# A change to a kernel

A Trainium2 kernel in Tile. Each change is traced through the code before it is run; then its result is given, and at the end why.

## The inputs

From the reference program:

~~~python
D_MODEL = 1024
BATCH = 1
SEQ = 512
DEPTH = 2
MIX_WIDTH = D_MODEL
CONV_CH = MIX_WIDTH // 2
CONV_GROUPS = 8
CONV_K = 31
DIFF_WIDTH = MIX_WIDTH - CONV_CH
HEAD_DIM = 64
N_DIFF_HEADS = DIFF_WIDTH // (2 * HEAD_DIM)
D_FF = 2816
NUM_BUCKETS = 32
MAX_DISTANCE = 128
BLOCK_Q = 128
EPS = 1e-6
IN_COLS = 2 * CONV_CH + 3 * DIFF_WIDTH
kernel_name = "hybrid_conformer_conv_diffattn_macaron"
_drawn_inputs = setup_inputs
def setup_inputs(seed: int = 0) -> dict:
    key = jax.random.key(seed)
    ks = jax.random.split(key, 24)
    f32 = jnp.float32
    def nrm(k, shape, scale):
        return jax.random.normal(k, shape, f32) * scale
    def gain(k, shape):
        return 1.0 + 0.02 * jax.random.normal(k, shape, f32)
    L = DEPTH
    return {
        "x": jax.random.normal(ks[0], (BATCH, SEQ, D_MODEL), f32),
        "rel_bias": nrm(ks[1], (NUM_BUCKETS, N_DIFF_HEADS), 0.5),
        "ffn1_norm": gain(ks[2], (L, D_MODEL)),
        "ffn1_w_gate": nrm(ks[3], (L, D_MODEL, D_FF), D_MODEL ** -0.5),
        "ffn1_w_up": nrm(ks[4], (L, D_MODEL, D_FF), D_MODEL ** -0.5),
        "ffn1_w_down": nrm(ks[5], (L, D_FF, D_MODEL), D_FF ** -0.5),
        "mix_norm": gain(ks[6], (L, D_MODEL)),
        "w_in": nrm(ks[7], (L, D_MODEL, IN_COLS), D_MODEL ** -0.5),
        "conv_w": nrm(ks[8], (L, CONV_K, CONV_CH), CONV_K ** -0.5),
        "conv_b": nrm(ks[9], (L, CONV_CH), 0.02),
        "conv_norm": gain(ks[10], (L, CONV_CH)),
        "q_norm": gain(ks[11], (L, HEAD_DIM)),
        "k_norm": gain(ks[12], (L, HEAD_DIM)),
        "lambda_q1": nrm(ks[13], (L, HEAD_DIM), 0.1),
        "lambda_k1": nrm(ks[14], (L, HEAD_DIM), 0.1),
        "lambda_q2": nrm(ks[15], (L, HEAD_DIM), 0.1),
        "lambda_k2": nrm(ks[16], (L, HEAD_DIM), 0.1),
        "subln_norm": gain(ks[17], (L, 2 * HEAD_DIM)),
        "w_out": nrm(ks[18], (L, MIX_WIDTH, D_MODEL), MIX_WIDTH ** -0.5),
        "ffn2_norm": gain(ks[19], (L, D_MODEL)),
        "ffn2_w_gate": nrm(ks[20], (L, D_MODEL, D_FF), D_MODEL ** -0.5),
        "ffn2_w_up": nrm(ks[21], (L, D_MODEL, D_FF), D_MODEL ** -0.5),
        "ffn2_w_down": nrm(ks[22], (L, D_FF, D_MODEL), D_FF ** -0.5),
    }
def setup_inputs(seed=0):
    import zlib
    import numpy as np
    out = dict(_drawn_inputs(seed))
    spreads = {}
    factors = {'ffn1_norm': 4.381,
     'conv_norm': 16.654,
     'q_norm': 5.292,
     'k_norm': 6.567,
     'lambda_q1': 2.735,
     'subln_norm': 15.885,
     'ffn2_norm': 6.408}
    for name, (base, spread) in spreads.items():
        noise = np.random.default_rng([zlib.crc32(name.encode()), seed]).standard_normal(out[name].shape)
        drawn = base * np.exp(spread * noise) if base else spread * noise
        out[name] = __import__('jax').numpy.asarray(drawn.astype(out[name].dtype))
    for name, factor in factors.items():
        out[name] = (out[name] * factor).astype(out[name].dtype)
    return out
~~~

## The kernel

This version passes the check below. Parts that the changes do not touch are left out, as marked.

~~~python
import math
from contextlib import ExitStack
import numpy as np
import concourse.bass as bass
import concourse.tile as tile
from concourse import mybir
from concourse._compat import with_exitstack
from concourse.masks import make_identity
F32 = mybir.dt.float32
F32R = mybir.dt.float32r
I32 = mybir.dt.int32
AF = mybir.ActivationFunctionType
ALU = mybir.AluOpType
AX = mybir.AxisListType
P = 128
DEPTH = 2
SEQ = 512
DM = 1024
KT = DM // P
NT = SEQ // P
DFF = 2816
FT = DFF // P
HALF = FT // 2
CC = 512
CT = CC // P
TAPS = 31
PAD = TAPS - 1
HEADS = 4
HD = 64
VD = 2 * HD
NBUCKET = 32
MAXDIST = 128
EPS = 1e-6
MASK = -1e30
RLEN = 640
STATS_AT = 5
IDLE = 9
HS = SEQ // 2
PARTS = ((0, 5, 0), (5, 8, 3), (13, 9, 3))
PLAIN = PARTS[0][1]
PIN = False
SPACE = 392
POOL_TAPS = (TAPS, 0, 0, 10)
_COLS = [
# ... lines 45 to 47 left out
_AT, NPAR = {}, 0
# ... lines 49 to 51 left out
def lambda_init(layer):
    return 0.8 - 0.6 * math.exp(-0.3 * layer)
@with_exitstack
def trunk(ctx: ExitStack, tc: tile.TileContext, xt, par, lamv, relb, onehot,
          gu1, dn1, wag, wqkv, wout, gu2, dn2, out):
    nc = tc.nc
    V, S, G, T = nc.vector, nc.scalar, nc.gpsimd, nc.tensor
    const = ctx.enter_context(tc.tile_pool(name="const", bufs=1))
    small = ctx.enter_context(tc.tile_pool(name="small", bufs=2))
    act = ctx.enter_context(tc.tile_pool(name="act", bufs=1))
    wp = ctx.enter_context(tc.tile_pool(name="wp", bufs=1))
    tmp = ctx.enter_context(tc.tile_pool(name="tmp", bufs=2))
    psum = ctx.enter_context(tc.tile_pool(name="psum", bufs=1, space=bass.MemoryType.PSUM))
    dram = ctx.enter_context(tc.tile_pool(name="dram", bufs=1, space=bass.MemoryType.DRAM))
    def f32(ap):
        return ap.bitcast(F32)
    BANKS = {"mm": 2, "sc": 2, "po": 2, "tp": 1, "y": 1}
    def bank(tag, name):
        return psum.tile([P, 512], F32, tag=tag, name=name, bufs=BANKS[tag])
    RING = {"wraw": 5, "whi": 4, "wlo": 4, "wraw2": 1, "whi2": 2, "wlo2": 2}
    def ring(tag, n=1024):
        dt = F32 if "raw" in tag else F32R
        return wp.tile([P, n], dt, tag=tag, name=tag, bufs=RING[tag])
    def parts_of(raw, hi, lo, eng=None, first=False, pin=False):
        if first:
            V.tensor_scalar(hi, raw, 1.0, None, op0=ALU.mult)
        else:
            S.activation(hi, raw, AF.Copy)
        low = (eng or V).tensor_tensor(out=lo, in0=raw, in1=f32(hi), op=ALU.subtract)
        if pin:
            tc.keep_in_program_order(low)
    def chunk(src, eng=None, pin=False):
        raw, hi, lo = ring("wraw"), ring("whi"), ring("wlo")
        nc.sync.dma_start(raw, src)
        parts_of(raw, hi, lo, eng, pin=pin)
        return hi, lo
    def by_halves(src):
        raw, got = ring("wraw"), []
        nc.sync.dma_start(raw, src)
        for h in (slice(0, 512), slice(512, 1024)):
            got.append((ring("whi2", 512), ring("wlo2", 512)))
            parts_of(raw[:, h], *got[-1])
        return got
    def gather(src, blocks, eng=None):
        raw, hi, lo = ring("wraw"), ring("whi"), ring("wlo")
# ... lines 97 to 106 left out
        return hi, lo
    def mm3(ps, w, x, start, stop, pin=False):
        (wh, wl), (xh, xl) = w, x
        first = T.matmul(ps, wh, xh, start=start, stop=False)
        if pin:
            tc.keep_in_program_order(first)
        T.matmul(ps, wh, xl, start=False, stop=False)
        T.matmul(ps, wl, xh, start=False, stop=stop)
    x = act.tile([P, KT, SEQ], F32, tag="x", name="x")
    acth = act.tile([P, KT, SEQ], F32R, tag="acth", name="acth")
    actl = act.tile([P, KT, SEQ], F32R, tag="actl", name="actl")
    pars = []
    for l in range(DEPTH):
        pt = const.tile([P, NPAR], F32, tag=f"par{l}", name=f"par{l}")
# ... lines 121 to 123 left out
    ones_r = const.tile([P, P + SPACE], F32R, tag="ones_r", name="ones_r")[:, :P]
    V.memset(f32(ones_r), 1.0)
    tc.keep_in_program_order(S.activation(const.tile([P, 1], F32, tag="warm", name="warm"), f32(ones_r[:, :1]), AF.Copy))
    ps = bank("tp", "ps_idle")
    for n in range(IDLE):
        mm = T.matmul(ps, ones_r, ones_r.unsqueeze(1).broadcast_to([P, NT, P]), start=True, stop=True)
# ... lines 130 to 134 left out
        for n, (raw, hi, lo) in enumerate(lead):
# ... lines 136 to 140 left out
    ident = const.tile([P, P], F32, tag="ident", name="ident")
    make_identity(nc, ident)
    ones = const.tile([P, P], F32, tag="ones", name="ones")
    G.memset(ones, 1.0)
    mhalf = const.tile([P, 16], F32, tag="mhalf", name="mhalf")
    G.memset(mhalf, -0.5)
    def col(l, name, i=0):
        c = _AT[name] + i
        return pars[l][:, c : c + 1]
    def rsqrt(v, n, use=""):
        y = small.tile([P, n], F32, tag=f"rs_y{n}{use}", name="rs_y")
        G.tensor_tensor(y, v, mhalf[:, :n], op=ALU.pow)
        return y
    def rows_rstd(s, dim, use="", pin=False):
        ps = bank("y", "ps_rows")
        for j in range(NT):
            mm = T.transpose(ps[:, j * P : (j + 1) * P], s[:, j * P : (j + 1) * P], ident)
            if pin:
                tc.keep_in_program_order(mm)
        v = small.tile([P, NT], F32, tag=f"rowv{use}", name="rowv")
        V.tensor_reduce(v, ps.rearrange("p (j c) -> p j c", j=NT), axis=AX.X, op=ALU.add)
        V.tensor_scalar(v, v, 1.0 / dim, EPS, op0=ALU.mult, op1=ALU.add)
        return rsqrt(v, NT, use), v
    def spread(rc, tag, pin=False):
        ps = bank("y", "ps_spread")
        for j in range(NT):
            mm = T.transpose(ps[:, j * P : (j + 1) * P], rc[:, j : j + 1].broadcast_to([P, P]), ident)
            if pin:
                tc.keep_in_program_order(mm)
        r = act.tile([P, SEQ], F32, tag=tag, name=tag)
        S.activation(r, ps, AF.Copy)
        return r
    class Prep:
        def __init__(self, l, gain):
            self.l, self.gain = l, gain
            self.hi, self.lo = acth, actl
            self.s = tmp.tile([P, SEQ], F32, tag="ssum", name="ssum", bufs=1)
        def tile(self, k, squares=True):
            g = col(self.l, self.gain, k)
            S.activation(self.hi[:, k, :], x[:, k, :], AF.Copy, scale=g)
            V.scalar_tensor_tensor(
                self.lo[:, k, :], x[:, k, :], g, f32(self.hi[:, k, :]), op0=ALU.mult, op1=ALU.subtract
            )
            if squares:
                self.squares(k)
        def squares(self, k, pin=False):
            sq = self.s if k == 0 else tmp.tile([P, SEQ], F32, tag="sq", name="sq")
            square = S.activation(sq, x[:, k, :], AF.Square)
            if pin:
                tc.keep_in_program_order(square)
            if k > 0:
                (V if pin else G).tensor_tensor(self.s, self.s, sq, op=ALU.add)
        def __getitem__(self, k):
            return self.hi[:, k, :], self.lo[:, k, :]
    def wpart(w, b, n=P):
        if isinstance(w, list):
            w, b = w[b // 4], b % 4
        return w[0][:, b * n : (b + 1) * n], w[1][:, b * n : (b + 1) * n]
    def products(pr, w, ps, i, at=None, amid=None):
        got = None
        for k in range(KT):
            if k == at:
                got = amid()
            mm3(ps, wpart(w[i], k), pr[k], k == 0, k == KT - 1, pin=at is not None and k in (0, at))
        return got
    def lead_products(pr, w, ps):
        for k in range(KT):
            for n in range(2):
                for i in range(2):
                    mm3(ps[n][i], wpart(w[n][i], k), pr[k], k == 0, k == KT - 1)
        for k in range(KT):
            pr.squares(k, pin=True)
    def first_products(pr, w, ps, early=False):
        if not early:
            rc, v = rows_rstd(pr.s, DM)
# ... lines 216 to 226 left out
        return rc, v, r
    def turn_tag(turn):
        return ("sc", "po", "mm")[turn % 3]
    def pair_banks(turn):
        tag = turn_tag(turn)
        return [bank(tag, "ps_pair") for _ in range(2)]
    class Halves:
        def __init__(self, fp, pr, r):
            self.th = fp.tile([P, 3, KT // 2, HS], F32R, tag="th", name="th")
            self.tl = fp.tile([P, 3, KT // 2, HS], F32R, tag="tl", name="tl")
            self.whole = []
            free = [f"{t}{n}" for t in ("hh", "hl") for n in range(5, 9)]
            a, b = slice(0, HS), slice(HS, SEQ)
            ht = fp.tile([P, 2, 3, HS], F32, tag="ht", name="ht")
            for j in range(KT // 2):
                for k in (j, j + KT // 2):
                    h = fp.tile([P, SEQ], F32, tag=free.pop(), name="hn")
                    V.scalar_tensor_tensor(h, x[:, k, :], col(pr.l, pr.gain, k), r, op0=ALU.mult, op1=ALU.mult)
                    self.whole.append((k, h))
                (_, ha), (_, hb) = self.whole[-2:]
                t = ht[:, j % 2]
                V.tensor_tensor(t[:, 1], hb[:, b], ha[:, b], op=ALU.subtract)
                V.tensor_tensor(ha[:, b], ha[:, a], ha[:, b], op=ALU.subtract)
                V.scalar_tensor_tensor(t[:, 0], ha[:, b], -1.0, hb[:, b], op0=ALU.mult, op1=ALU.subtract)
                V.scalar_tensor_tensor(t[:, 2], t[:, 0], -1.0, hb[:, a], op0=ALU.mult, op1=ALU.subtract)
                S.activation(self.th[:, :, j, :], t, AF.Copy)
                V.tensor_tensor(self.tl[:, :, j, :], t, f32(self.th[:, :, j, :]), op=ALU.subtract)
        def settle(self):
            for k, h in self.whole:
                S.activation(acth[:, k, :], h, AF.Copy)
                V.tensor_tensor(actl[:, k, :], h, f32(acth[:, k, :]), op=ALU.subtract)
        def get(self, name):
            if name[0] == "t" and name != "t1":
                n = int(name[1]) - 2
                return lambda j: (self.th[:, n, j, :], self.tl[:, n, j, :])
            k0, c = {"b11": (0, 0), "t1": (0, HS), "b21": (KT // 2, 0), "b22": (KT // 2, HS)}[name]
            return lambda j: (acth[:, k0 + j, c : c + HS], actl[:, k0 + j, c : c + HS])
    def pinned(ins, pin=PIN):
        if pin:
            tc.keep_in_program_order(ins)
        return ins
    def halves_of(t):
        return t[:, :HS], t[:, HS:]
    def by_two(t):
        return t.rearrange("p (n c) -> p n c", n=2)
    class Unit:
        WIDE = {"A": ("", 1024), "B": ("", 1024), "C": ("", 1024), "D": ("2", 512)}
        def __init__(self, fp, turn):
            self.fp, self.turn = fp, turn
            self.parts, self.raw, self.cols = {}, {}, {}
        def sums(self, u1, u2, g1, g2, d, m0, m1):
            G.tensor_tensor(d, g1, u1, op=ALU.add)
            G.tensor_tensor(u1, u1, u2, op=ALU.add)
            G.tensor_tensor(m0, u1, g1, op=ALU.add)
            G.tensor_tensor(m1, m0, g2, op=ALU.add)
        def hi(self, k, pin=PIN):
            tag, n = self.WIDE[k]
            hi, lo = ring("whi" + tag, n), ring("wlo" + tag, n)
            self.parts[k] = hi, lo
            pinned(S.activation(hi[:, : self.cols[k]], self.raw[k][:, : self.cols[k]], AF.Copy), pin)
        def lo(self, k, pin=PIN):
            (hi, lo), c = self.parts[k], self.cols[k]
            pinned(V.tensor_tensor(out=lo[:, :c], in0=self.raw[k][:, :c], in1=f32(hi[:, :c]), op=ALU.subtract), pin)
        def w(self, k, b):
            c = slice(b * P, (b + 1) * P)
            return self.parts[k][0][:, c], self.parts[k][1][:, c]
        def product(self, ps, todo, first=False):
            for n, ((wh, wl), (xh, xl)) in enumerate(todo):
                for i, (l, r) in enumerate(((wh, xh), (wh, xl), (wl, xh))):
                    mm = T.matmul(ps, l, r, start=first and i == n == 0, stop=False, skip_group_check=True)
                    if i == n == 0:
                        tc.keep_in_program_order(mm)
        def go(self, ps, wt, xt, first=False):
            self.product(ps, [(self.weights(wt, j), self.feats(xt, j)) for j in range(self.steps)], first)
        def begin(self):
            self.banks = pair_banks(self.turn)
            self.a, self.d = halves_of(self.banks[0])
            self.b, self.c = halves_of(self.banks[1])
            self.keep = self.fp.tile([P, 4, HS], F32, tag="gn", name="keep", bufs=2)
        def body(self, nxt, prev, prev2):
# ... lines 307 to 321 left out
            pinned(S.activation(self.keep[:, :2], by_two(self.banks[0]), AF.Copy))
            if prev:
                prev.finish(0)
            if nxt and self.early_free:
                nxt.lo("B")
            if prev:
                prev.finish(1)
            if nxt:
                nxt.hi("D")
                nxt.lo("D")
            if prev:
                prev.finish(2)
            self.go(self.b, "g2", "b21")
            self.middle()
            if nxt:
                nxt.hi("C")
            if prev2:
                prev2.extras()
            self.go(self.c, "all", "b22")
            self.go(self.a, "g1u2u1", "t2")
            pinned(S.activation(self.keep[:, 2], self.a, AF.Copy))
            self.close()
            if nxt:
                nxt.lo("C")
                if not self.early_free:
                    nxt.hi("B")
                    nxt.lo("B")
        early_free = True
        def early(self):
            pass
        def middle(self):
            pass
        def finish(self, n):
            pass
        def extras(self):
            pass
    class GateUp(Unit):
        steps = KT // 2
        def __init__(self, fp, turn, halves, g, u, n, gated):
            super().__init__(fp, turn)
            self.halves, self.src, self.n, self.gated = halves, (g, u), n, gated
        def load(self):
            u, g = ring("wraw"), ring("wraw")
            nc.sync.dma_start(u, self.src[1])
            nc.sync.dma_start(g, self.src[0])
            d, more = ring("wraw2", 512), ring("wraw")
            h = slice(0, 512), slice(512, 1024)
            self.sums(u[:, h[0]], u[:, h[1]], g[:, h[0]], g[:, h[1]], d, more[:, h[0]], more[:, h[1]])
            self.raw = {"A": u, "B": g, "C": more, "D": d}
            self.cols = {k: n for k, (_, n) in self.WIDE.items()}
        AT = {"u2u1": ("A", 0), "u2": ("A", 4), "g1": ("B", 0), "g2": ("B", 4), "g1u2u1": ("C", 0), "all": ("C", 4),
              "g1u1": ("D", 0)}
        def weights(self, wt, j):
            k, b = self.AT[wt]
            return self.w(k, b + j)
        def feats(self, xt, j):
            return self.halves.get(xt)(j)
        def close(self):
            g, two = self.keep[:, 0::2], by_two(self.banks[1])
            pinned(V.tensor_tensor(two, two, g, op=ALU.add))
            pinned(S.activation(g, two, AF.Silu))
        def rest(self):
            a, d, keep, us = self.a, self.d, self.keep, by_two(self.banks[0])
            self.go(a, "g1u1", "t3")
            pinned(V.tensor_tensor(d, a, keep[:, 3], op=ALU.add))
            pinned(V.tensor_tensor(a, a, keep[:, 1], op=ALU.add))
            pinned(V.scalar_tensor_tensor(us, us, -1.0, keep[:, 0::2], op0=ALU.mult, op1=ALU.mult))
        def finish(self, n):
            self.gated.add(self.n, self.banks[0], n)
        def extras(self):
            self.gated.combine(self.n, self.banks[0])
    class Down(Unit):
        def __init__(self, fp, turn, dn, m0, many, pairs, q, h, after, last):
            super().__init__(fp, turn)
            self.dn, self.m0, self.many, self.steps, self.q, self.h = dn, m0, many, pairs, q, h
            self.after, self.last = after, last
            self.early_free = q > 0
        def load(self):
            A, B = 2 * self.q, 2 * self.q + 1
            whole, over, J = min(self.many, 8), max(self.many - 8, 0), self.steps * P
            def pull(raw, at, m, k, end):
                while k < end:
                    half, f = divmod(self.m0 + k, HALF)
                    b, w = m * HALF + f, 1
                    while (b + w) % 8 and k + w < end and f + w < HALF:
                        w += 1
                    c = b % 8
                    nc.sync.dma_start(raw[:, at : at + w * P], self.dn[half, b // 8][:, c * P : (c + w) * P])
                    at, k = at + w * P, k + w
            u, g, d = ring("wraw"), ring("wraw"), ring("wraw2", 512)
            pull(u, 0, B, 0, whole)
            pull(g, 0, A, 0, whole)
            more = ring("wraw")
            at = {"D": J, "C": 2 * J}
            raw = {"D": d, "C": more}
            where = ("D", "D") if J + 2 * over * P <= 512 else ("D", "C")
            self.ninth = []
            for n, m in enumerate((A, B)):
                k = where[n]
                self.ninth.append((k, at[k] // P))
                pull(raw[k], at[k], m, whole, self.many)
                at[k] += over * P
            def odd_even(t):
                t = t[:, : 2 * J].rearrange("p (j e c) -> p e j c", e=2, c=P)
                return t[:, 0], t[:, 1]
            def row(t, n):
                return t[:, n * J : (n + 1) * J].rearrange("p (j c) -> p j c", c=P)
            self.sums(*odd_even(u), *odd_even(g), row(d, 0), row(more, 0), row(more, 1))
            self.raw = {"A": u, "B": g, "C": more, "D": d}
            self.cols = {"A": whole * P, "B": whole * P, **at}
        def weights(self, wt, j):
            k, b = {"u2u1": ("A", 2 * j), "u2": ("A", 2 * j + 1), "g1": ("B", 2 * j), "g2": ("B", 2 * j + 1),
                    "g1u2u1": ("C", j), "all": ("C", self.steps + j), "g1u1": ("D", j)}[wt]
            return self.w(k, b)
        def feats(self, xt, j):
            return self.h.get(xt, j)
        def plain(self, ps, n, first=False):
            if 2 * self.steps == self.many:
                return
            w = [
                self.w("BA"[n], k) if k < 8 else self.w(*self.ninth[n])
                for k in range(2 * self.steps, self.many)
            ]
            self.product(ps, zip(w, self.h.hh[2 * self.steps :]), first)
        def spare(self):
            if 2 * self.steps < self.many:
                self.ps = bank(("tp", "y")[self.q % 2], "ps_d")
                self.plain(self.ps, 1, first=True)
        def early(self):
            if self.early_free:
                self.spare()
        def middle(self):
            if self.early_free and not self.last:
                self.plain(self.banks[1], 0)
        def into(self, m, ps, scale):
            pinned(V.scalar_tensor_tensor(
                by_two(x[:, m, :]), ps, scale, by_two(x[:, m, :]), op0=ALU.mult, op1=ALU.add
            ))
        def close(self):
            A, B = 2 * self.q, 2 * self.q + 1
            two, keep = by_two(self.banks[1]), self.keep
            if not self.early_free or self.last:
                self.plain(self.banks[1], 0)
            pinned(V.tensor_tensor(two, two, keep[:, 0::2], op=ALU.add))
            self.into(A, two, 0.5)
            self.after(A)
            if not self.early_free:
                self.spare()
            if 2 * self.steps < self.many:
                two = by_two(self.ps)
                pinned(V.tensor_tensor(two, two, keep[:, 1::2], op=ALU.subtract))
                self.into(B, two, 0.5)
        def rest(self):
            self.go(self.a, "g1u1", "t3")
            B = 2 * self.q + 1
            if 2 * self.steps < self.many:
                self.into(B, self.a.unsqueeze(1).broadcast_to([P, 2, HS]), -0.5)
            else:
                pinned(V.tensor_tensor(self.d, self.a, self.keep[:, 3], op=ALU.add))
                pinned(V.tensor_tensor(self.a, self.a, self.keep[:, 1], op=ALU.add))
                self.into(B, by_two(self.banks[0]), -0.5)
            self.after(B)
    class Gated:
        def __init__(self, fp, pairs):
            self.fp, self.pairs = fp, pairs
            self.hh, self.sums, self.held, self.slots = [], [], {}, []
        def part(self):
            if not self.slots:
                ht = self.fp.tile([P, 3, SEQ], F32R, tag="ht", name="hs")
                self.slots = [lambda n=n: ht[:, n] for n in range(3)]
                tags = [(act, "rb", None)] + [(self.fp, f"s{n}", None) for n in range(5)]
                tags += [(tmp, "ssum", 1), (tmp, "sq", None), (tmp, "sq", None)]
                self.slots += [
                    lambda pool=pool, tag=tag, bufs=bufs: pool.tile(
                        [P, SEQ], F32R, tag=tag, name="hs", **({"bufs": bufs} if bufs else {}))
                    for pool, tag, bufs in tags
                ]
            return self.slots.pop(0)()
        def plain(self, n, us):
            hi = self.fp.tile([P, SEQ], F32R, tag=f"hh{n}", name="hh")
            lo = self.fp.tile([P, SEQ], F32R, tag=f"hl{n}", name="hl")
            S.activation(hi, us, AF.Copy)
            V.tensor_tensor(lo, us, f32(hi), op=ALU.subtract)
            self.hh.append((hi, lo))
        def paired(self, n):
            return n < 2 * self.pairs
        def add(self, n, us, step):
            a, b = slice(0, HS), slice(HS, SEQ)
            first = self.paired(n) and n % 2 == 0
            if step == 0:
                if first:
                    self.held[n] = self.fp.tile([P, SEQ], F32, tag=("hh8", "hl8")[n // 2 % 2], name="hold")
                    pinned(S.activation(self.held[n], us, AF.Copy))
                else:
                    self.part_hi(n, us)
            if step == 1:
                if first:
                    pinned(V.tensor_tensor(us[:, b], self.held[n][:, a], us[:, b], op=ALU.subtract))
                    self.part_hi(n, us)
                else:
                    self.part_lo(us)
            if step == 2 and first:
                self.part_lo(us)
        def part_hi(self, n, us):
            hi = self.fp.tile([P, SEQ], F32R, tag=f"hh{n}", name="hh")
            lo = self.fp.tile([P, SEQ], F32R, tag=f"hl{n}", name="hl")
            pinned(S.activation(hi, us, AF.Copy))
            self.hh.append((hi, lo))
        def part_lo(self, us):
            hi, lo = self.hh[-1]
            pinned(V.tensor_tensor(lo, us, f32(hi), op=ALU.subtract))
        def combine(self, n, us):
            if not self.paired(n) or n % 2 == 0:
                return
            a, b = slice(0, HS), slice(HS, SEQ)
            t = self.held[n - 1]
            pinned(V.tensor_tensor(t[:, b], us[:, b], t[:, b], op=ALU.subtract))
            pinned(V.scalar_tensor_tensor(t[:, a], t[:, a], -1.0, t[:, b], op0=ALU.mult, op1=ALU.subtract))
            pinned(V.scalar_tensor_tensor(us[:, a], us[:, a], -1.0, t[:, a], op0=ALU.mult, op1=ALU.subtract))
            hi, lo, four = (self.part() for _ in range(3))
            pinned(S.activation(hi, t, AF.Copy))
            pinned(S.activation(four[:, a], us[:, a], AF.Copy))
            pinned(V.tensor_tensor(lo, t, f32(hi), op=ALU.subtract))
            pinned(V.tensor_tensor(four[:, b], us[:, a], f32(four[:, a]), op=ALU.subtract))
            self.sums.append((hi, lo, four))
        def get(self, name, j):
            a, b = slice(0, HS), slice(HS, SEQ)
            if name == "t4":
                return self.sums[j][2][:, a], self.sums[j][2][:, b]
            hi, lo = self.sums[j][:2] if name in ("t2", "t3") else self.hh[2 * j + (name[0] == "b" and name[1] == "2")]
            c = a if name in ("b11", "b21", "t2") else b
            return hi[:, c], lo[:, c]
    def ffn(pr, gu, dn, after, turn, lead=None, aside=None):
        with tc.tile_pool(name="ffn", bufs=1) as fp:
            r = halves = None
            held, h = [], Gated(fp, 0)
            for m in range(PLAIN):
                if m == 4 and aside:
                    aside()
                if lead and m < 2:
                    w = lead[m]
                else:
                    w = [(by_halves if lead and m == 2 else chunk)(gu[m, 0]), chunk(gu[m, 1])]
                held.append((m, w, pair_banks(turn + m)))
                if m == 0:
                    continue
                if m == 1 and lead:
                    lead_products(pr, [h[1] for h in held], [h[2] for h in held])
                    continue
                if m == 1:
                    _, _, r = first_products(pr, [h[1] for h in held], [h[2] for h in held])
                elif r is None:
                    rc = products(pr, w, held[-1][2][0], 0, 4, lambda: rows_rstd(pr.s, DM, pin=True)[0])
                    r = products(pr, w, held[-1][2][1], 1, 3, lambda: spread(rc, "rb", pin=True))
                else:
                    for i in range(2):
                        products(pr, w, held[-1][2][i], i)
                for n, _, ps in held:
                    gs = fp.tile([P, 2, SEQ], F32, tag="gn", name="gs", bufs=2)
# ... lines 581 to 586 left out
                held = []
                if not halves:
                    halves = Halves(fp, pr, r)
            turn += PLAIN
            halves.settle()
            blocks = [divmod(kk, HALF) for kk in range(PLAIN)]
            blocks = [(half, m * HALF + f) for m in range(KT) for half, f in blocks]
            w = None
            for m in range(KT):
                ps = bank(turn_tag(turn + m // 2), "ps_d")
                for kk in range(PLAIN):
                    b = m * PLAIN + kk
                    if b % 8 == 0:
                        w = gather(dn, blocks[b : b + 8])
                    mm3(ps, wpart(w, b % 8), h.hh[kk], kk == 0, kk == PLAIN - 1)
                V.scalar_tensor_tensor(x[:, m, :], ps, 0.5, x[:, m, :], op0=ALU.mult, op1=ALU.add)
            turn += KT // 2
            units = []
            for m0, many, pairs in PARTS[1:]:
                h = Gated(fp, pairs)
                for n in range(many):
                    units.append(GateUp(fp, turn, halves, gu[m0 + n, 0], gu[m0 + n, 1], n, h))
                    turn += 1
                end = m0 + many == FT
                for q in range(KT // 2):
                    units.append(Down(fp, turn, dn, m0, many, pairs, q, h, after if end else lambda m: None,
                                      end and q == KT // 2 - 1))
                    turn += 1
            units[0].load()
            for k in "ABDC":
                units[0].hi(k, False)
                units[0].lo(k, False)
            for n, unit in enumerate(units):
                unit.body(units[n + 1] if n + 1 < len(units) else None, units[n - 1] if n else None,
                          units[n - 2] if n > 1 else None)
            units[-1].rest()
        return turn
    skew = []
    def make_bias():
        ext = small.tile([NBUCKET + 1, HEADS], F32, tag="relb", name="relb", bufs=1)
        V.memset(ext, MASK)
        nc.gpsimd.dma_start(ext[:NBUCKET, :], relb)
        d1 = dram.tile([HEADS, RLEN], F32, tag="d1", name="d1")
        for a, n in ((0, 512), (512, RLEN - 512)):
            oh = tmp.tile([P, SEQ], F32, tag="sq", name="oneh")[: NBUCKET + 1, :n]
            nc.gpsimd.dma_start(oh, onehot[:, a : a + n])
            row = tmp.tile([P, SEQ], F32, tag="sq", name="brow")[:HEADS, :n]
# ... lines 634 to 637 left out
        d2 = dram.tile([HEADS, P, RLEN], F32, tag="d2", name="d2")
# ... lines 639 to 641 left out
    def make_scalars():
        for l in range(DEPTH):
            t = tmp.tile([P, SEQ], F32, tag="sq", name="lamv")
# ... lines 645 to 649 left out
            d = small.tile([P, 2], F32, tag="lamd", name="lamd", bufs=1)
            V.tensor_reduce(d, pr, axis=AX.X, op=ALU.add)
            e = small.tile([P, 2], F32, tag="lame", name="lame", bufs=1)
            S.activation(e, d, AF.Exp)
            nl = const.tile([P, 1], F32, tag=f"nlam{l}", name=f"nlam{l}")
            V.scalar_tensor_tensor(nl, e[:, 1:2], -lambda_init(l), e[:, 0:1], op0=ALU.add, op1=ALU.subtract)
            nlam.append(nl)
            g = const.tile([P, 2], F32, tag=f"gq{l}", name=f"gq{l}")
# ... lines 658 to 663 left out
            g = const.tile([P, 1], F32, tag=f"gsub{l}", name=f"gsub{l}")
            G.tensor_scalar(g, col(l, "subln_norm"), math.sqrt(VD) * (1.0 - lambda_init(l)), None, op0=ALU.mult)
            gsub.append(g)
            g = const.tile([P, CT], F32, tag=f"ghalf{l}", name=f"ghalf{l}")
# ... lines 668 to 672 left out
    def mixer(l, pr, after, turn):
        with tc.tile_pool(name="mix", bufs=1) as mp, tc.tile_pool(name="mt", bufs=2) as mt:
# ... lines 675 to 678 left out
            def conv_in(c):
# ... lines 680 to 683 left out
                if c == 1:
# ... lines 685 to 687 left out
                    row["eps"] = small.tile([P, NT], F32, tag="rowe", name="rowe")
                    V.tensor_scalar(row["eps"], v, HD * EPS, None, op0=ALU.mult)
                    S.activation(small.tile([P, NT], F32, tag="rowx", name="rowx"), row["eps"], AF.Exp)
# ... lines 691 to 693 left out
                for n, _, ps in held:
                    gl = mt.tile([P, SEQ], F32, tag="gl", name="gl", bufs=1)
# ... lines 696 to 699 left out
                    u = mp.tile([P, PAD + SEQ], F32, tag="u", name="u", bufs=4)
# ... lines 701 to 704 left out
            qz = mp.tile([P, 2, HEADS, SEQ], F32, tag="qz", name="qz")
            kt = mp.tile([P, HEADS, SEQ], F32, tag="kt", name="kt")
            vv = mp.tile([P, NT, HEADS, VD], F32, tag="vv", name="vv")
            wts, qns = {}, {}
            def project(which, pair):
# ... lines 710 to 724 left out
                for n, j in enumerate(js):
                    sq = tmp.tile([P, SEQ], F32, tag="sq", name="sq")
                    S.activation(sq, ps[n], AF.Square)
                    V.tensor_reduce(ss[:, n, :], sq.rearrange("p (g d) -> p g d", d=HD), axis=AX.X, op=ALU.add)
                v = small.tile([P, 2, 8], F32, tag="qkv", name="qkv", bufs=2)
                V.tensor_tensor(v, ss, ep, op=ALU.add)
                rq = rsqrt(v.rearrange("p j g -> p (j g)"), 16).rearrange("p (j g) -> p j g", j=2)
                for n, j in enumerate(js):
                    qn = mt.tile([P, SEQ], F32, tag="e0", name="qn", bufs=4)
# ... lines 734 to 738 left out
            def project_values(j):
                if 2 not in wts:
                    wts[2] = [chunk(wqkv[l, 2, kc], G) for kc in range(KT // 2)]
                t = slice(j * P, (j + 1) * P)
                ps = bank("mm", "ps_v")
                for k in range(KT):
                    wh, wl = wpart(wts[2][k // 2], k % 2, 512)
                    xh, xl = pr[k]
                    T.matmul(ps, xh[:, t], wh, start=k == 0, stop=False)
                    T.matmul(ps, xh[:, t], wl, start=False, stop=False)
                    T.matmul(ps, xl[:, t], wh, start=False, stop=k == KT - 1)
                S.activation(vv[:, j].rearrange("p h d -> p (h d)"), ps, AF.Copy, scale=row["c"][:, j : j + 1])
            def to_features(which, pair):
                for j in (2 * pair, 2 * pair + 1):
                    qn, pt = qns[which, j]
                    for h in range(HEADS):
                        T.transpose(pt[:, h * P : (h + 1) * P], qn[:, h * P : (h + 1) * P], ident)
                    pt = pt.rearrange("p (h t) -> p h t", h=HEADS)
                    t = slice(j * P, (j + 1) * P)
                    if which == 1:
                        S.activation(kt[:, :, t], pt, AF.Copy)
                    else:
                        for m in range(2):
                            S.activation(qz[:, m, :, t], pt, AF.Copy, scale=gq[l][:, m : m + 1])
            ch, cl = acth, actl
            ys = [None] * CT
            csum = mp.tile([P, SEQ], F32, tag="csum", name="csum")
            def conv_square(c, y):
                if c == 0:
                    S.activation(csum, y, AF.Square)
                else:
                    sq = mt.tile([P, SEQ], F32, tag="csq", name="csq", bufs=1)
                    S.activation(sq, y, AF.Square)
                    G.tensor_tensor(csum, csum, sq, op=ALU.add)
                if c == CT - 1:
                    for k in range(CT):
                        tc.keep_in_program_order(
                            G.tensor_scalar(ys[k], ys[k], ghalf[l][:, k : k + 1], None, op0=ALU.mult)
                        )
            def conv_taps(c, n, then=None):
                wc = _AT["conv_w"] + c * TAPS
                yp = None
                if n:
                    yp = mp.tile([P, SEQ], F32, tag="yp%d" % (n < TAPS), name="yp")
                    G.tensor_scalar(yp, us[c][:, 0:SEQ], pars[l][:, wc : wc + 1], col(l, "conv_b", c),
                                    op0=ALU.mult, op1=ALU.add)
                    for t in range(1, n):
                        p = mt.tile([P, SEQ], F32, tag="prod", name="prod")
# ... lines 787 to 807 left out
            def conv_finish(rcv):
                rcv = spread(rcv, "rb")
                for c in range(CT):
                    z = ys[c]
                    G.tensor_tensor(z, z, rcv, op=ALU.mult)
                    th = bank("y", "ps_th")
                    S.activation(th, z, AF.Tanh)
                    V.scalar_tensor_tensor(z, th, 1.0, z, op0=ALU.add, op1=ALU.mult)
                    S.activation(ch[:, c, :], z, AF.Copy)
                    G.tensor_tensor(cl[:, c, :], z, f32(ch[:, c, :]), op=ALU.subtract)
            steps = [(i, h) for i in reversed(range(NT)) for h in range(HEADS)]
            sums, pos, maps, ats = {}, {}, {}, {}
            def softmaxes(i, h):
                W = (i + 1) * P
                tq = slice(i * P, W)
                if h == 0:
                    sums[i] = small.tile([P, 2, HEADS], F32, tag="sums", name="sums")
                scs = [bank(tag, "ps_sc")[:, :W] for tag in ("sc", "po")]
                e0 = mt.tile([P, SEQ], F32, tag="e0", name="e", bufs=4)[:, :W]
# ... lines 827 to 829 left out
                for m, (sc, e) in enumerate(zip(scs, (e0, scs[1]))):
                    mn = small.tile([P, 1], F32, tag=f"mn{m}", name="mn")
# ... lines 832 to 836 left out
                r2 = small.tile([P, 1], F32, tag="r2", name="r2")
                V.reciprocal(r2, sm[:, 1, h : h + 1])
                c2 = small.tile([P, 1], F32, tag="c2", name="c2")
# ... lines 840 to 842 left out
            def keys_first(i, h):
                pt = bank("tp", "ps_at")
                for j in range(i + 1):
                    t = slice(j * P, (j + 1) * P)
                    T.transpose(pt[:, t], maps[i, h][:, t], ident)
                at = mt.tile([P, SEQ], F32, tag="at", name="at")
                S.activation(at[:, : (i + 1) * P], pt[:, : (i + 1) * P], AF.Copy)
                ats[i, h] = at
            def values(i, h):
# ... lines 852 to 859 left out
                se = small.tile([P, HEADS], F32, tag="se", name="se")
                S.activation(se, sums[i][:, 0, :], AF.Square, scale=math.sqrt(VD * EPS))
                sq = tmp.tile([P, SEQ], F32, tag="sq", name="sq")
                S.activation(sq, po, AF.Square)
                so = small.tile([P, HEADS], F32, tag="so", name="so")
# ... lines 865 to 867 left out
                ov = mt.tile([P, HEADS, VD], F32, tag="ov", name="ov")
# ... lines 869 to 874 left out
            def block_out(i):
                tq = slice(i * P, (i + 1) * P)
                po = pos[i]
                for h in range(HEADS):
                    T.transpose(po[:, h * P : (h + 1) * P], outs[i][:, h, :], ident)
                pt = po.rearrange("p (h t) -> p h t", h=HEADS)
                S.activation(ch[:, CT:, tq], pt, AF.Copy, scale=gsub[l])
                V.scalar_tensor_tensor(
                    cl[:, CT:, tq], pt, gsub[l], f32(ch[:, CT:, tq]), op0=ALU.mult, op1=ALU.subtract
                )
            def attend(n):
                if n < len(steps):
                    softmaxes(*steps[n])
                if 2 <= n < len(steps) + 2:
                    keys_first(*steps[n - 2])
                if 3 <= n < len(steps) + 3:
                    values(*steps[n - 3])
                if n >= 5 and steps[n - 5][1] == HEADS - 1:
                    block_out(steps[n - 5][0])
# ... lines 894 to 904 left out
            bias = mp.tile([P, HEADS, SEQ], F32, tag="bias", name="bias")
# ... lines 906 to 912 left out
            def next_wo():
                wo.append(chunk(wout[l, 0, len(wo)], G, pin=True))
# ... lines 915 to 940 left out
    for k in range(KT):
        pr.tile(k, squares=False)
    def aside():
        make_scalars()
        make_bias()
    turn = 0
    for l in range(DEPTH):
        nxt = {}
        def then(l2, gain):
            def after(m):
                if m == 0:
                    nxt["p"] = Prep(l2, gain)
                nxt["p"].tile(m)
            return after
        def last(m):
            nc.sync.dma_start(out[m], x[:, m, :])
        turn = ffn(pr, gu1[l], dn1[l], then(l, "mix_norm"), turn, *((lead, aside) if l == 0 else ()))
        mixer(l, nxt["p"], then(l, "ffn2_norm"), turn)
        turn = ffn(nxt["p"], gu2[l], dn2[l], then(l + 1, "ffn1_norm") if l + 1 < DEPTH else last, 0)
# ... lines 960 to 974 left out
def _layout(inp):
    a = {k: np.asarray(v) for k, v in inp.items()}
    L = DEPTH
# ... lines 978 to 1007 left out
_ORDER = ["xt", "par", "lamv", "relb", "onehot", "gu1", "dn1", "wag", "wqkv", "wout", "gu2", "dn2"]
def kernel(**inputs):
# ... lines 1010 to 1013 left out
    args = [
        nc.dram_tensor(f"in_{n}", arrays[n].shape, mybir.dt.from_np(arrays[n].dtype), kind="ExternalInput").ap()
        for n in _ORDER
    ]
    args.append(nc.dram_tensor("out_0", (KT, P, SEQ), F32, kind="ExternalOutput").ap())
# ... lines 1019 to 1024 left out
~~~

## The check

Each version is built for the chip and then run in the instruction-level simulator with its race detector on. The run must end, and the outputs must be finite and agree with the reference within bounds. A version can fail by a data race, a semaphore race, a deadlock, NaN or inf, wrong values, a read of memory that it has not written, or a refusal by the build. The simulator fills memory that was never written with NaN and refuses most reads of bytes that still belong to an earlier tile. Tile gives a tile its slot at its first write; tiles of one tag take their slots in the order in which the code first writes them, while other ready work may be reordered; a deadlock over slots is found when the kernel is built.

## Change 1, to the kernel above

~~~diff
--- before.py
+++ after.py
@@ -36,7 +36,7 @@
 STATS_AT = 5
 IDLE = 9
 HS = SEQ // 2
-PARTS = ((0, 5, 0), (5, 8, 3), (13, 9, 3))
+PARTS = ((0, 5, 0), (5, 8, 4), (13, 9, 3))
 PLAIN = PARTS[0][1]
 PIN = False
 SPACE = 392
@@ -271,8 +271,8 @@
         return t.rearrange("p (n c) -> p n c", n=2)
     class Unit:
         WIDE = {"A": ("", 1024), "B": ("", 1024), "C": ("", 1024), "D": ("2", 512)}
-        def __init__(self, fp, turn):
-            self.fp, self.turn = fp, turn
+        def __init__(self, fp):
+            self.fp = fp
             self.parts, self.raw, self.cols = {}, {}, {}
         def sums(self, u1, u2, g1, g2, d, m0, m1):
             G.tensor_tensor(d, g1, u1, op=ALU.add)
@@ -335,31 +335,34 @@
             self.middle()
             if nxt:
                 nxt.hi("C")
-            if prev2:
-                prev2.extras()
+            if prev2 and not prev2.soon:
+                prev2.combine()
             self.go(self.c, "all", "b22")
             self.go(self.a, "g1u2u1", "t2")
             pinned(S.activation(self.keep[:, 2], self.a, AF.Copy))
             self.close()
+            if prev and prev.soon:
+                prev.combine()
             if nxt:
                 nxt.lo("C")
                 if not self.early_free:
                     nxt.hi("B")
                     nxt.lo("B")
-        early_free = True
+        early_free, soon = True, False
         def early(self):
             pass
         def middle(self):
             pass
         def finish(self, n):
             pass
-        def extras(self):
+        def combine(self):
             pass
     class GateUp(Unit):
         steps = KT // 2
-        def __init__(self, fp, turn, halves, g, u, n, gated):
-            super().__init__(fp, turn)
+        def __init__(self, fp, halves, g, u, n, gated):
+            super().__init__(fp)
             self.halves, self.src, self.n, self.gated = halves, (g, u), n, gated
+            self.soon = n == 2 * gated.pairs - 1 and n + 1 == gated.many
         def load(self):
             u, g = ring("wraw"), ring("wraw")
             nc.sync.dma_start(u, self.src[1])
@@ -388,14 +391,14 @@
             pinned(V.scalar_tensor_tensor(us, us, -1.0, keep[:, 0::2], op0=ALU.mult, op1=ALU.mult))
         def finish(self, n):
             self.gated.add(self.n, self.banks[0], n)
-        def extras(self):
+        def combine(self):
             self.gated.combine(self.n, self.banks[0])
     class Down(Unit):
-        def __init__(self, fp, turn, dn, m0, many, pairs, q, h, after, last):
-            super().__init__(fp, turn)
+        def __init__(self, fp, dn, m0, many, pairs, q, h, after, early_free, last):
+            super().__init__(fp)
             self.dn, self.m0, self.many, self.steps, self.q, self.h = dn, m0, many, pairs, q, h
             self.after, self.last = after, last
-            self.early_free = q > 0
+            self.early_free = early_free
         def load(self):
             A, B = 2 * self.q, 2 * self.q + 1
             whole, over, J = min(self.many, 8), max(self.many - 8, 0), self.steps * P
@@ -442,7 +445,7 @@
                 self.w("BA"[n], k) if k < 8 else self.w(*self.ninth[n])
                 for k in range(2 * self.steps, self.many)
             ]
-            self.product(ps, zip(w, self.h.hh[2 * self.steps :]), first)
+            self.product(ps, zip(w, (self.h.hh[k] for k in range(2 * self.steps, self.many))), first)
         def spare(self):
             if 2 * self.steps < self.many:
                 self.ps = bank(("tp", "y")[self.q % 2], "ps_d")
@@ -482,9 +485,10 @@
                 self.into(B, by_two(self.banks[0]), -0.5)
             self.after(B)
     class Gated:
-        def __init__(self, fp, pairs):
-            self.fp, self.pairs = fp, pairs
-            self.hh, self.sums, self.held, self.slots = [], [], {}, []
+        def __init__(self, fp, pairs, many):
+            self.fp, self.pairs, self.many = fp, pairs, many
+            self.hold = ("hh7", "hl7") if many > 8 else ("hh8", "hl8")
+            self.hh, self.sums, self.held, self.slots = {}, [], {}, []
         def part(self):
             if not self.slots:
                 ht = self.fp.tile([P, 3, SEQ], F32R, tag="ht", name="hs")
@@ -502,7 +506,7 @@
             lo = self.fp.tile([P, SEQ], F32R, tag=f"hl{n}", name="hl")
             S.activation(hi, us, AF.Copy)
             V.tensor_tensor(lo, us, f32(hi), op=ALU.subtract)
-            self.hh.append((hi, lo))
+            self.hh[n] = hi, lo
         def paired(self, n):
             return n < 2 * self.pairs
         def add(self, n, us, step):
@@ -510,7 +514,7 @@
             first = self.paired(n) and n % 2 == 0
             if step == 0:
                 if first:
-                    self.held[n] = self.fp.tile([P, SEQ], F32, tag=("hh8", "hl8")[n // 2 % 2], name="hold")
+                    self.held[n] = self.fp.tile([P, SEQ], F32, tag=self.hold[n // 2 % 2], name="hold")
                     pinned(S.activation(self.held[n], us, AF.Copy))
                 else:
                     self.part_hi(n, us)
@@ -519,16 +523,16 @@
                     pinned(V.tensor_tensor(us[:, b], self.held[n][:, a], us[:, b], op=ALU.subtract))
                     self.part_hi(n, us)
                 else:
-                    self.part_lo(us)
+                    self.part_lo(n, us)
             if step == 2 and first:
-                self.part_lo(us)
+                self.part_lo(n, us)
         def part_hi(self, n, us):
             hi = self.fp.tile([P, SEQ], F32R, tag=f"hh{n}", name="hh")
             lo = self.fp.tile([P, SEQ], F32R, tag=f"hl{n}", name="hl")
             pinned(S.activation(hi, us, AF.Copy))
-            self.hh.append((hi, lo))
-        def part_lo(self, us):
-            hi, lo = self.hh[-1]
+            self.hh[n] = hi, lo
+        def part_lo(self, n, us):
+            hi, lo = self.hh[n]
             pinned(V.tensor_tensor(lo, us, f32(hi), op=ALU.subtract))
         def combine(self, n, us):
             if not self.paired(n) or n % 2 == 0:
@@ -554,7 +558,7 @@
     def ffn(pr, gu, dn, after, turn, lead=None, aside=None):
         with tc.tile_pool(name="ffn", bufs=1) as fp:
             r = halves = None
-            held, h = [], Gated(fp, 0)
+            held, h = [], Gated(fp, 0, PLAIN)
             for m in range(PLAIN):
                 if m == 4 and aside:
                     aside()
@@ -601,17 +605,24 @@
                     mm3(ps, wpart(w, b % 8), h.hh[kk], kk == 0, kk == PLAIN - 1)
                 V.scalar_tensor_tensor(x[:, m, :], ps, 0.5, x[:, m, :], op0=ALU.mult, op1=ALU.add)
             turn += KT // 2
-            units = []
+            units, downs = [], []
             for m0, many, pairs in PARTS[1:]:
-                h = Gated(fp, pairs)
-                for n in range(many):
-                    units.append(GateUp(fp, turn, halves, gu[m0 + n, 0], gu[m0 + n, 1], n, h))
-                    turn += 1
+                h = Gated(fp, pairs, many)
+                gates = [
+                    GateUp(fp, halves, gu[m0 + n, 0], gu[m0 + n, 1], n, h)
+                    for n in (*range(8, many), *range(min(many, 8)))
+                ]
                 end = m0 + many == FT
-                for q in range(KT // 2):
-                    units.append(Down(fp, turn, dn, m0, many, pairs, q, h, after if end else lambda m: None,
-                                      end and q == KT // 2 - 1))
-                    turn += 1
+                units += gates[:1] + downs + gates[1:]
+                downs = [
+                    Down(fp, dn, m0, many, pairs, q, h, after if end else lambda m: None, q > 0 or not end,
+                         end and q == KT // 2 - 1)
+                    for q in range(KT // 2)
+                ]
+            units += downs
+            for unit in units:
+                unit.turn = turn
+                turn += 1
             units[0].load()
             for k in "ABDC":
                 units[0].hi(k, False)
~~~

### Trace

1. The diff, in order.
 - `PARTS`: the middle part goes from 3 pairs to 4, with 8 blocks.
 - `Unit.__init__`: `turn` leaves the constructor. PSUM tags "sc"/"po"/"mm" depend on it.
 - `body`: `extras` becomes `combine`. It is called on `prev2` if not `soon`, and on `prev` after `close` if `soon`.
 - `GateUp`: `soon` is set from `gated.pairs` and `gated.many`.
 - `Down`: `early_free` becomes an argument, and `plain` indexes `hh` by key.
 - `Gated`: `hh` is a dict, and the hold tags are hh7/hl7 when `many > 8`, else hh8/hl8. `part_lo` takes `n`.
 - `ffn`: the third part's gate 8 is placed before the second part's Downs, and turns are numbered at the end.

2. Unit order. Part (5, 8, 4): `range(8, 8)` is empty, so the gates are 0..7. Part (13, 9, 3): the gates are 8, 0, ..., 7. The list is g0..g7, G8, D0..D3, G0..G7, E0..E3, which is 8+1+4+8+4 = 25 units. The old count was 8+4+9+4 = 25, so the `turn` handed to the mixer is the same. G8 reads `gu[21]`, and FT is 22. `unit.turn = turn` runs before `units[0].load()`, and the printed reader of `turn` is `begin`. No unset name there.

3. `soon`. It is n == 2*pairs-1 and n+1 == many. In the second part n=7 gives 7 == 7 and 8 == 8, so true. In the third, n=5 gives 6 == 9, false. With pairs 0 no GateUp exists. Down inherits `soon = False` and the empty `combine`. So g1, g3 and g5 are combined in the bodies of g3, g5 and g7, and g7 in G8's body. G8 as `prev2` meets `if not self.paired(n) or n % 2 == 0: return`. Each paired odd gate is combined exactly once.

4. Is g7's data ready in G8's body? `prev.finish(0)` makes `part_hi(7)` and `finish(1)` makes `part_lo(7)`, both traced before `close` and the new call. Of `us`, `combine` then overwrites only `us[:, a]`, after those reads. The bank belongs to g7's tag, which returns three turns later, at D1. Tile orders the engines on that bank. This closes.

5. Do the sum slots suffice? `part()` lists three slices of "ht", then "rb", s0..s4, "ssum", "sq", "sq": 3+1+5+3 = 12. Four pairs take 12. Pair 0 gets ht 0..2, pair 1 rb, s0, s1, pair 2 s2..s4, pair 3 ssum, sq, sq. The passing code took nine, so the last three are first used now. Had there been a thirteenth call, it would have rebuilt the list; there is none.

6. Who else holds "ssum" and "sq" meanwhile? `Prep.s` takes "ssum" with one buffer; `first_products` or the `rows_rstd` in `ffn` reads it before `Halves`, and nothing printed reads it later. The next `Prep` is built in `after(0)`, called from E0's `close`; the second part's `after` is `lambda m: None`. E0 comes after the last reader of pair 3, D3's `rest`. "sq" has two buffers (the pool's default), needed by `lo` and `four` together. `aside()` uses "sq" at m == 4 of the plain phase, earlier in the code. The next writer is `Prep.squares` from E0 on. All earlier "sq" tiles get their last read without depending on g7. Could a cycle arise? `combine(7)` waits for g7's matmuls, and D0's matmuls wait for `combine(7)`; both edges point forward in code order. With `PIN = False` the elementwise instructions are not kept in program order either.

7. Types and sizes: the tmp tiles are `[P, SEQ]` F32R, 2048 bytes per partition, equal to the F32 tiles of those tags. `hi`, `four` and `lo` are written in full as F32R before `get` hands them out: `four[:, a]` by the scalar engine, `four[:, b]` by the vector engine. No new SBUF tag appears, so the space total does not grow.

8. Hold tags. Second part: n=0 in hh8, 2 in hl8, 4 in hh8, 6 in hl8. Hold 0 is last read in g3's body, and hold 4 is written in g5's; hold 2 is last read in g5's, and hold 6 is written in g7's. Hold 6 is read by `combine(7)` in G8's body. G8 itself writes hh8/hl8 through `finish(0)` and `finish(1)` in D0's body, which is later. The second part's Downs read hh0..hh7 only, so G8's early pair collides with none of them.

9. Third part: n=0 holds in hh7, 2 in hl7, 4 in hh7. The first hold is made in G1's body; D3's products end in G0's body at the latest, with D3's `rest`. hh7's old reader has then been traced. Hold 4 in hh7 is last read by `combine(5)` in G7's body; G7's `part_hi` takes hh7 and hl7 in E0's body. The order holds. hh8 from G8 stays untouched until E3.

10. The dict keys. `get` asks for 2j and 2j+1 with j < steps; `plain` asks for k in 6..8 in the third part. G8, G6 and G7 have written these keys when Python evaluates them. E0 has `early_free = q > 0 or not end` = False, so its `spare` waits for `close`, after `finish` of G7. The phase of PLAIN blocks reads `h.hh[kk]`; its call of `plain` lies in left-out lines, and the method already used `n` for its tag.

11. Down with 4 pairs of 8. J = 512, whole = 8, over = 0. `J + 2 * over * P <= 512` holds, so `ninth` points into "D" and its pulls are empty. `row(d, 0)` is d[:, :512], filling its 512 columns. `row(more, 1)` ends at 1024, the ring's width. `odd_even` views 1024 columns, j = 4. `cols` are 1024, 1024, 512, 1024, and the highest indices, A 7, C 7 and D 3, fit.

12. `plain` and `spare` return or skip since 8 == 8. So `self.ps` is never made, and `close` skips its use. With no plain products, B's last use is "g2", before `middle`, so `early_free = True` for D0 matches the gates' ring order. The whi/wlo rings keep four buffers, and C's later allocation is unchanged.

13. The `else` branch of `Down.rest` now runs for the first time. It sets d = a + keep[3] and a = a + keep[1], then `into(B, by_two(banks[0]), -0.5)`. Is the sign right? The other branch subtracts keep[1] and keep[3] from its plain products at scale 0.5 and adds a at -0.5, giving -0.5(a + keep) per half, the same. GateUp's `rest` has the same two adds and negates too. keep[:, 3] is written in left-out lines of `body`, shared by both classes; the old `close` read it through `keep[:, 1::2]`. d is written after a is read and before a is overwritten.

14. Legality: each of these vector instructions has one PSUM input and one SBUF input, within the Trainium skill's PSUM rule that a VectorE instruction takes at most one tensor input from PSUM. Outputs to PSUM are fp32, a 4-byte dtype. The pool engine touches only SBUF.

15. Weighing. No fault survived. The riskiest new access is pair 3 living in "ssum" and the two "sq" buffers across D0..D3. It is closed by `after if end else lambda m: None`, which keeps every other writer of those tags behind D3. The untested `else` branch agrees with the old algebra. What remains open is the left-out part of `body` (order of `load`, `rest`, `early`) and a slight change of rounding. The forecast is a pass.

Verdict before the run: it passes the check (chance of passing: 85 in 100).

### Result

The version passed the check.

## Why change 1 passed

A near version deadlocked:

~~~text
DeadlockException: Deadlock detected!
Tile hold_2112 (needed by I-2113, InstActivation from kernel.py::521) is waiting for a slot of tag 'hh7' of pool 'ffn' (bufs=1); all of that tag's slots are held by hh_1973.
Tile whi2_2369 (needed by I-2371, InstActivation from kernel.py::286) is waiting for a slot of tag 'whi2' (without tag= or offset=, a tile's tag is its name) of pool 'wp' (bufs=2); all of that tag's slots are held by whi2_2119, whi2_2245.
Tile ps_pair_2305 (needed by I-2325, InstMatmult from kernel.py::296) is waiting for a slot of tag 'mm' of pool 'psum' (bufs=2); all of that tag's slots are held by ps_pair_1910, ps_pair_2306.
[cut]
~~~

From that version to this one (the hunks that bear on the fault; 3 others are left out):

~~~diff
--- before.py
+++ after.py
@@ -487,10 +487,7 @@
     class Gated:
         def __init__(self, fp, pairs, many):
-            self.fp, self.pairs = fp, pairs
-            self.at = [8, *range(many - 1)] if many > 8 else list(range(many))
-            self.hold = "hh7", "hl7"
-            if many <= 8:
-                self.hold = "hh8", "hl8"
-            self.hh, self.sums, self.held, self.slots = [], [], {}, []
+            self.fp, self.pairs, self.many = fp, pairs, many
+            self.hold = ("hh7", "hl7") if many > 8 else ("hh8", "hl8")
+            self.hh, self.sums, self.held, self.slots = {}, [], {}, []
         def part(self):
             if not self.slots:
@@ -527,14 +524,14 @@
                     self.part_hi(n, us)
                 else:
-                    self.part_lo(us)
+                    self.part_lo(n, us)
             if step == 2 and first:
-                self.part_lo(us)
+                self.part_lo(n, us)
         def part_hi(self, n, us):
-            hi = self.fp.tile([P, SEQ], F32R, tag=f"hh{self.at[n]}", name="hh")
-            lo = self.fp.tile([P, SEQ], F32R, tag=f"hl{self.at[n]}", name="hl")
+            hi = self.fp.tile([P, SEQ], F32R, tag=f"hh{n}", name="hh")
+            lo = self.fp.tile([P, SEQ], F32R, tag=f"hl{n}", name="hl")
             pinned(S.activation(hi, us, AF.Copy))
-            self.hh.append((hi, lo))
-        def part_lo(self, us):
-            hi, lo = self.hh[-1]
+            self.hh[n] = hi, lo
+        def part_lo(self, n, us):
+            hi, lo = self.hh[n]
             pinned(V.tensor_tensor(lo, us, f32(hi), op=ALU.subtract))
         def combine(self, n, us):
@@ -612,5 +609,8 @@
             for m0, many, pairs in PARTS[1:]:
                 h = Gated(fp, pairs, many)
-                gates = [GateUp(fp, halves, gu[m0 + n, 0], gu[m0 + n, 1], n, h) for n in range(many)]
+                gates = [
+                    GateUp(fp, halves, gu[m0 + n, 0], gu[m0 + n, 1], n, h)
+                    for n in (*range(8, many), *range(min(many, 8)))
+                ]
                 end = m0 + many == FT
                 units += gates[:1] + downs + gates[1:]
~~~

The likeliest break is the gate moved ahead of the second part's Downs: its `finish` runs in D0's body and writes fp tiles while D0..D3 still read hh0..hh7. Two lines keep this right. `for n in (*range(8, many), *range(min(many, 8)))` makes the early gate block 8, which is unpaired (8 >= 6), so it takes only hh8 and hl8. `soon` moves `combine` of block 7 into that gate's own body, so hold 6 leaves hl8 before D0's body rewrites it.

The near version put n=0 first. Block 0 is paired, so `add` opens a hold, with tag hh7. The message has `hold_2112` waiting for hh7, held by `hh_1973`, likely block 7 of the second part. That tile is free only after D3's `b22` products, the last that read it. D2 has the early gate's PSUM tag, three turns on, and needs that bank back, yet the gate's finish starts with the hold: a cycle. The waiting `ps_pair_2305` on 'mm' is likely this edge; the message does not name the units.

The rule comes from the stated check and the message: a slot must be freed by work that does not depend on its next writer. Here the holds use hh7 only from G1's body, after D3's `rest`.

The trace in hindsight. The forecast was right. Steps 8 and 9 decided it: the early gate takes only hh8/hl8, after `combine(7)`, and the first hold in hh7 comes in G1's body. Step 6 closed the other real risk, the "ssum" and "sq" slots. Recounted: 25 units, 12 slots for four pairs, `gu[21]`, J = 512, banks returning after three turns. Steps 10, 12 and 13 touch left-out lines: the call of Gated's `plain`, the ring order in `body`, and the writing of `keep[:, 3]`. The pass settles for the simulator the doubts on load order, on the first use of `Down.rest`'s `else` branch and on rounding; a chip run is not run.

To carry over. When a producer is moved ahead of consumers that still hold single-buffer tags, list every tag its own finish writes, temporary holds included, and check that each is free before work that later needs the producer's bank.
